# A change to a kernel

A Trainium2 kernel in Tile. Each change is traced through the code before it is run; then its result is given, and at the end why.

## The inputs

From the reference program:

~~~python
D_MODEL = 1024
BATCH = 1
SEQ = 2048
DEPTH = 1
HEAD_DIM = 64
A_Q_HEADS = 8
A_KV_HEADS = 2
A_GROUP = A_Q_HEADS // A_KV_HEADS
B_HEADS = 4
B_V_DIM = 2 * HEAD_DIM
A_Q = A_Q_HEADS * HEAD_DIM
A_KV = A_KV_HEADS * HEAD_DIM
B_QK = B_HEADS * 2 * HEAD_DIM
B_V = B_HEADS * B_V_DIM
MIX_WIDTH = A_Q + B_V
IN_WIDTH = A_Q + 2 * A_KV + 2 * B_QK + B_V
D_FF = 4 * D_MODEL
GRID_W = 64
ROPE_THETA = 10000.0
REL_BUCKETS = 32
REL_MAX_DIST = 128
Q_BLOCK = 128
EPS = 1e-6
kernel_name = "hymba_style_gqa_diffattn_encoder_layer"
_drawn_inputs = setup_inputs
def setup_inputs(seed: int = 0) -> dict:
    key = jax.random.key(seed)
    ks = jax.random.split(key, 20)
    f32 = jnp.float32
    nrm = lambda k, shape, s: jax.random.normal(k, shape, f32) * s
    return {
        "x": nrm(ks[0], (BATCH, SEQ, D_MODEL), 1.0),
        "attn_norm_g": 1.0 + nrm(ks[1], (DEPTH, D_MODEL), 0.05),
        "w_in": nrm(ks[2], (DEPTH, D_MODEL, IN_WIDTH), D_MODEL ** -0.5),
        "a_q_norm_g": 1.0 + nrm(ks[3], (DEPTH, HEAD_DIM), 0.05),
        "a_k_norm_g": 1.0 + nrm(ks[4], (DEPTH, HEAD_DIM), 0.05),
        "b_q_norm_g": 1.0 + nrm(ks[5], (DEPTH, HEAD_DIM), 0.05),
        "b_k_norm_g": 1.0 + nrm(ks[6], (DEPTH, HEAD_DIM), 0.05),
        "lambda_q1": nrm(ks[7], (DEPTH, HEAD_DIM), 0.1),
        "lambda_k1": nrm(ks[8], (DEPTH, HEAD_DIM), 0.1),
        "lambda_q2": nrm(ks[9], (DEPTH, HEAD_DIM), 0.1),
        "lambda_k2": nrm(ks[10], (DEPTH, HEAD_DIM), 0.1),
        "b_subln_g": 1.0 + nrm(ks[11], (DEPTH, B_V_DIM), 0.05),
        "rel_bias": nrm(ks[12], (REL_BUCKETS, B_HEADS), 0.5),
        "w_out": nrm(ks[13], (DEPTH, MIX_WIDTH, D_MODEL), MIX_WIDTH ** -0.5),
        "mlp_norm_g": 1.0 + nrm(ks[14], (DEPTH, D_MODEL), 0.05),
        "w_up": nrm(ks[15], (DEPTH, D_MODEL, D_FF), D_MODEL ** -0.5),
        "w_down": nrm(ks[16], (DEPTH, D_FF, D_MODEL), D_FF ** -0.5),
    }
def setup_inputs(seed=0):
    import zlib
    import numpy as np
    out = dict(_drawn_inputs(seed))
    spreads = {}
    factors = {'a_q_norm_g': 8.0,
     'a_k_norm_g': 8.0,
     'lambda_k1': 23.44,
     'lambda_q2': 31.866,
     'lambda_k2': 53.156,
     'lambda_q1': 8.0}
    for name, (base, spread) in spreads.items():
        noise = np.random.default_rng([zlib.crc32(name.encode()), seed]).standard_normal(out[name].shape)
        drawn = base * np.exp(spread * noise) if base else spread * noise
        out[name] = __import__('jax').numpy.asarray(drawn.astype(out[name].dtype))
    for name, factor in factors.items():
        out[name] = (out[name] * factor).astype(out[name].dtype)
    return out
~~~

## The kernel

This version passes the check below. Parts that the changes do not touch are left out, as marked.

~~~python
import math
from contextlib import ExitStack
import numpy as np
import concourse.bass as bass
import concourse.bacc as bacc
import concourse.tile as tile
from concourse import mybir
from concourse.bass_utils import run_bass_kernel_spmd
F32 = mybir.dt.float32
F32R = mybir.dt.float32r
AF = mybir.ActivationFunctionType
ALU = mybir.AluOpType
AX = mybir.AxisListType
PSUM = bass.MemoryType.PSUM
DRAM = bass.MemoryType.DRAM
P = 128
D = 1024
S = 2048
NT = S // P
ND = D // P
HD = 64
DFF = 4096
EPS = 1e-6
LAMBDA_INIT = 0.8 - 0.6 * math.exp(0.0)
BIGNEG = -3.0e38
GROUPS = ("A", "B0", "B1")
def w_in_columns(rows, group):
    if group == "A":
        return rows[:, 0:768]
    c0 = 0 if group == "B0" else 256
    return rows[:, 768:2304].rearrange("p (s c) -> p s c", s=3)[:, :, c0 : c0 + 256]
# ... lines 32 to 42 stand in the diff
    def pools(self, es, **fixed):
        return lambda n, b, **k: es.enter_context(self.tc.tile_pool(name=n, bufs=b, reuse_waits="tile", **fixed, **k))
    def constants(self, pool):
        nc, ap = self.nc, self.ap
        self.ident = pool.tile([P, P], F32, name="ident")
        self.dma(self.ident, ap["ident"])
        self.ones = pool.tile([P, 1], F32, name="ones")
        nc.vector.memset(self.ones, 1.0)
        self.mhalf = pool.tile([P, 16], F32, name="mhalf")
        nc.vector.memset(self.mhalf, -0.5)
        self.g_mix = pool.tile([P, 1], F32, name="g_mix")
        self.r_a = pool.tile([P, 8, NT], F32, name="r_a")
# ... lines 55 to 60 stand in the diff
        self.vb_d = pool.tile([2, S, 512], F32R, name="vb_d")
        self.va_d = pool.tile([S, P], F32, name="va_d")
        self.bias_d = pool.tile([4, 4096], F32, name="bias_d")
        self.bias_rep = pool.tile([4, P, 4096], F32, name="bias_rep")
        self.mix_d = pool.tile([D, S], F32, name="mix_d")
        self.hb_d = pool.tile([2, 4, P, 4, 512], F32, name="hb_d")
        self.ht_d = pool.tile([2, 4, P, 4, 512], F32, name="ht_d")
        self.wt_d = pool.tile([16, P, 512], F32, name="wt_d")
        self.us_d = pool.tile([7, 8, P, 16, P], F32, name="us_d")
        self.x1_d = pool.tile([S, D], F32, name="x1_d")
    def prologue(self, pool, wk, pst):
# ... lines 72 to 75 left out
        for i, n in enumerate(("lambda_q1", "lambda_k1", "lambda_q2", "lambda_k2")):
# ... lines 77 to 80 left out
        sm = pool.tile([P, 2], F32, name="sm")
        nc.vector.tensor_reduce(sm, pr, AX.X, ALU.add)
        ex = pool.tile([P, 2], F32, name="ex")
        nc.scalar.activation(ex, sm, AF.Exp)
        nc.vector.tensor_tensor(self.neglam, ex[:, 1:2], ex[:, 0:1], ALU.subtract)
        nc.vector.tensor_scalar(self.neglam, self.neglam, -LAMBDA_INIT, None, op0=ALU.add)
        top = pool.tile([P, 1], F32, name="top")
        nc.vector.tensor_reduce(top, sm, AX.X, ALU.max)
# ... lines 89 to 93 left out
        for i in range(8):
            cs = slice(i * 512, (i + 1) * 512)
            oh = wk([512], "onehot")
            self.dma(oh[0:32, :], ap["onehot"][:, cs])
            ps = pst.tile([P, 512], F32, name="pt")
            nc.tensor.matmul(ps[0:4, :], rb, oh[0:32, :], start=True, stop=True)
            fr = wk([512], "frow")
            nc.vector.tensor_copy(fr[0:4, :], ps[0:4, :])
            self.dma(self.bias_d[:, cs], fr[0:4, :])
            yield
        for h in range(4):
            for i in range(2):
                rows = slice(i * HD, (i + 1) * HD)
                self.dma(self.bias_rep[h, rows, :], self.bias_d[h : h + 1, :].broadcast_to([HD, 4096]))
                yield
    def rstd(self, pool, ss, n, scale, name):
        nc = self.nc
        ms = pool.tile([P, n], F32, name=name + "_ms")
        nc.vector.tensor_scalar(ms, ss, scale, EPS, op0=ALU.mult, op1=ALU.add)
# ... lines 113 to 128 left out
            pt = pst.tile([P, 4, P], F32, name="pt")
            for k in range(4):
                j = half * 4 + k
                nc.tensor.transpose(pt[:, k, :], xt[:, j * P : (j + 1) * P], self.ident)
            put(half, pt)
    def projections(self):
        nc, tc, ap = self.nc, self.tc, self.ap
# ... lines 136 to 141 stand in the diff
            psq = pool("psq", 2, space=PSUM)
            def wk(shape, name):
                t = wkp.tile([P, 640], F32, name=name, tag="wk")
                n = int(np.prod(shape))
                t = t[:, 0:n]
                return t.rearrange("p (a b) -> p a b", b=shape[1]) if len(shape) == 2 else t
            hs = {}
            def hidden(t):
                xt = xp.tile([P, D], F32, name="xt")
                self.dma(xt, ap["x"][0, t * P : (t + 1) * P, :])
                if t < NT - 1:
                    hi = hp.tile([P, ND, P], F32R, name="h_hi")
                    lo = hp.tile([P, ND, P], F32R, name="h_lo")
                else:
                    hi = xp.tile([P, ND, P], F32R, name="hx_hi", tag="xt")
                    lo = xp.tile([P, ND, P], F32R, name="hx_lo", tag="xt")
                sl = lambda a, half: a[:, half * 4 : half * 4 + 4, :]
                self.norm_transpose(xt, hi, sm, psh, "h", lambda half, pt: self.split(sl(hi, half), sl(lo, half), pt))
                hs[t] = hi, lo
            g_in = cst.tile([P, ND], F32, name="g_in")
            w = {}
            def weights(g, stage=None):
                w[g] = wp[g].tile([P, ND, 768], F32R, name="w_hi" + g), wp[g].tile([P, ND, 768], F32R, name="w_lo" + g)
                wh, wl = w[g]
                if stage:
                    raws = wp[GROUPS[-1]].tile([P, ND, 768], F32, name="w_raw" + g, tag=stage)
                for j in range(ND):
                    raw = raws[:, j, :] if stage else xp.tile([P, D], F32, name="xt")[:, 0:768]
                    src = w_in_columns(ap["w_in"][0, j * P : (j + 1) * P, :], g)
                    self.dma(raw if g == "A" else raw.rearrange("p (s c) -> p s c", s=3), src)
                    gj = g_in[:, j : j + 1]
                    nc.scalar.activation(wh[:, j, :], raw, AF.Copy, scale=gj)
                    nc.vector.scalar_tensor_tensor(wl[:, j, :], raw, gj, as32(wh[:, j, :]), op0=ALU.mult, op1=ALU.subtract)
                    if g == GROUPS[0] and j == ND // 2:
                        hidden(1)
            def gains():
# ... lines 178 to 180 left out
                for i, n in enumerate(("q", "k")):
# ... lines 182 to 190 left out
            def heads(t, g):
                ts = slice(t * P, (t + 1) * P)
# ... lines 193 to 197 left out
                for ps, c0, n in ((pq, 0, 512), (pv, 512, 256)):
                    for j in range(ND):
                        for k, (a, b) in enumerate(((hi, wh), (hi, wl), (lo, wh))):
                            nc.tensor.matmul(
                                ps, a[:, j, :], b[:, j, c0 : c0 + n],
                                start=(j == 0 and k == 0), stop=(j == ND - 1 and k == 2),
# ... lines 204 to 209 left out
                for ps, h0, h1 in parts:
                    nc.scalar.activation(sq[:, h0 * HD : h1 * HD], ps, AF.Square)
                ss = sm.tile([P, nh], F32, name="qss")
                nc.vector.tensor_reduce(ss, per_head(sq), AX.X, ALU.add)
                r = self.rstd(sm, ss, nh, 1.0 / HD, "qk")
                qn = wk([nh, HD], "qn")
                for ps, h0, h1 in parts:
                    rb = r[:, h0:h1].rearrange("p (h o) -> p h o", o=1).broadcast_to([P, h1 - h0, HD])
                    nc.vector.tensor_tensor(qn[:, h0:h1, :], per_head(ps), rb, ALU.mult)
                qo = wk([nh, HD], "qo")
                if isA:
                    va = sm.tile([P, P], F32, name="va")
                    nc.scalar.copy(va, pv[:, 128:256])
                    self.dma(self.va_d[ts, :], va)
                    cs = sm.tile([P, 2, HD], F32, name="cs")
                    self.dma(cs, ap["rope"][ts, :].rearrange("p (a d) -> p a d", a=2))
                    cg = sm.tile([P, 2, HD], F32, name="cg")
                    sg = sm.tile([P, 2, HD], F32, name="sg")
                    nc.gpsimd.tensor_tensor(cg, gq, cs[:, 0:1, :].broadcast_to([P, 2, HD]), ALU.mult)
                    nc.gpsimd.tensor_tensor(sg, gs, cs[:, 1:2, :].broadcast_to([P, 2, HD]), ALU.mult)
                    t2 = wk([nh, HD], "t2")
                    for i, (h0, h1) in enumerate(((0, 8), (8, 10))):
# ... lines 232 to 235 left out
                        for half in range(2):
                            b0 = half * 32
                            for part in range(2):
                                o0, i0 = b0 + part * 16, b0 + (1 - part) * 16
                                nc.vector.tensor_tensor(
                                    t2[:, h0:h1, o0 : o0 + 16], qn[:, h0:h1, i0 : i0 + 16],
                                    sg[:, i : i + 1, o0 : o0 + 16].broadcast_to([P, n, 16]), ALU.mult,
                                )
                    nc.vector.tensor_tensor(qo, qo, t2, ALU.add)
                else:
                    for i in range(2):
                        hsl = slice(4 * i, 4 * i + 4)
# ... lines 248 to 252 left out
                    for i in range(2):
                        self.dma(self.vb_d[i, ts, bi * 256 : bi * 256 + 256], vt[:, i, :])
                nb = nh // 2
                qf = qo.rearrange("p h d -> p (h d)")
                oh = op.tile([P, 5, P], F32R, name="oh")
                ol = op.tile([P, 5, P], F32R, name="ol")
                for b0 in range(0, nb, 4):
# ... lines 260 to 263 left out
                    self.split(oh[:, b0 : b0 + n, :], ol[:, b0 : b0 + n, :], pt[:, 0:n, :])
                spans = [(0, 0, 5)] if isA else [(0, 5 + 2 * bi, 2), (2, 9 + 2 * bi, 2)]
                for i, src in enumerate((oh, ol)):
                    for s0, d0, n in spans:
                        dst = self.qkT[i, d0 * P : (d0 + n) * P, ts].rearrange("(b p) t -> p b t", p=P)
                        self.dma(dst, src[:, s0 : s0 + n, :])
# ... lines 270 to 284 left out
            side = self.prologue(sm, wk, pst)
            for n, (t, g) in enumerate(items):
# ... lines 287 to 292 left out
    def attention(self):
        with ExitStack() as es:
            pool = self.pools(es)
            psc = pool("ps_sc", 3, space=PSUM)
            self.ps_score = lambda name: psc.tile([P, 512], F32, name=name, tag="score")
            self.ps_tb, self.ps_ob = pool("ps_tb", 1, space=PSUM), pool("ps_ob", 1, space=PSUM)
            self.ps_sa, self.ps_oa = pool("ps_sa", 2, space=PSUM), pool("ps_oa", 1, space=PSUM)
            self.attn, self.a_queries = [], []
# ... lines 301 to 307 stand in the diff
            step = lambda g: next(g, None)
            for n in range(16 * 32 + 40):
                for g, at in ((b_scores, 0), (a_maxima, 8)):
                    if n % 16 == at:
                        for _ in range(16):
                            step(g)
                if n % 2 == 0 and n >= 32:
# ... lines 315 to 317 left out
            for g in (a_values, b_values):
                for _ in g:
                    pass
    def b_scores(self, kp, tp, qp, sp, sm):
        nc = self.nc
        for h in range(4):
            src = self.bias_rep[h]
            T = {}
            K = [kp.tile([P, S], F32R, name="Kb") for _ in range(2)]
# ... lines 327 to 333 left out
            for qc in range(S // QB):
# ... lines 335 to 342 left out
                for qb in range(QB // P):
                    qg = qc * (QB // P) + qb
                    Pm, ls = [], []
                    for c in range(2):
                        Sm = sp.tile([P, S], F32, name="Sm")
                        mx = sm.tile([P, 4], F32, name="mx")
                        for kk in range(4):
                            ks = slice(kk * 512, kk * 512 + 512)
                            ps = self.ps_score("ps_s")
                            for i in range(2):
                                nc.tensor.matmul(
                                    ps, Q[:, c, i, qb * P : (qb + 1) * P], K[c][:, ks], start=(i == 0), stop=(i == 1)
# ... lines 355 to 357 left out
                            nc.vector.tensor_tensor_reduce(
                                out=Sm[:, ks], in0=ps, in1=T[t0][:, o - t0 : o - t0 + 512], scale=1.0, scalar=BIGNEG,
                                op0=ALU.add, op1=ALU.max, accum_out=mx[:, kk : kk + 1],
# ... lines 361 to 363 left out
                        negm = sm.tile([P, 1], F32, name="negm")
                        nc.vector.tensor_reduce(negm, mx, AX.X, ALU.max, negate=True)
                        if c == 0:
                            nc.vector.tensor_tensor(negm, negm, self.lns, ALU.add)
                        l = self.l_b[:, h, qg : qg + 1] if c == 0 else sm.tile([P, 1], F32, name="l1")
                        nc.scalar.activation(Sm, Sm, AF.Exp, bias=negm, accum_out=l)
                        Pm.append(Sm)
                        ls.append(l)
                        if c == 0:
                            yield
                    cf = sm.tile([P, 1], F32, name="cf")
# ... lines 375 to 377 left out
                    nc.gpsimd.tensor_tensor(Pm[0], Pm[0], Pm[1], ALU.add)
                    attn.append(Pm[0])
                    if qb == QB // P - 1:
                        self.attn.append((h, q0, attn))
                    yield
    def b_values(self, vp, ptp, op):
        nc = self.nc
        NQ = QB // P
        for h in range(4):
            V = [vp.tile([P, NT, P], F32R, name="Vb") for _ in range(2)]
            for i in range(2):
                self.dma(V[i], self.vb_d[i, :, h * P : (h + 1) * P].rearrange("(n p) e -> p n e", p=P))
            for qc in range(S // QB):
                hh, q0, attn = self.attn.pop(0)
                assert hh == h
                po = self.ps_ob.tile([P, QB], F32, name="po_b")
                for kp2 in range(NT // 2):
# ... lines 395 to 399 left out
                    th = ptp.tile([P, 2, QB], F32R, name="th")
                    tl = ptp.tile([P, 2, QB], F32R, name="tl")
                    self.split(th, tl, pt.rearrange("p k b q -> p k (b q)"))
                    for kk in range(2):
                        kb = kp2 * 2 + kk
                        for n, (a, b) in enumerate(((0, th), (1, th), (0, tl))):
                            nc.tensor.matmul(
                                po, V[a][:, kb, :], b[:, kk, :],
# ... lines 408 to 414 left out
    def a_maxima(self, kp, qp, sm):
        nc = self.nc
        NQ = QA // P
        for g in range(2):
# ... lines 419 to 425 left out
            for h0 in (g * 4, g * 4 + 2):
                for q0 in range(0, S, QA):
# ... lines 428 to 430 left out
                    for i, dst in ((0, Q[0:HD]), (0, Q[HD:P]), (1, Q1[0:HD])):
                        self.dma(dst, self.qkT[i, r0 : r0 + P, q0 : q0 + QA].rearrange("(c p) t -> p c t", c=2))
                    for i in range(2):
                        negms = sm.tile([P, NQ], F32, name="negma")
                        for qb in range(NQ):
                            mx = sm.tile([P, 4], F32, name="mxa")
                            for kk in range(4):
                                ps = self.ps_score("ps_m")
                                nc.tensor.matmul(
                                    ps, Q[:, i, qb * P : (qb + 1) * P], K[:, kk * 512 : kk * 512 + 512], start=True, stop=True
                                )
                                nc.vector.tensor_reduce(mx[:, kk : kk + 1], ps, AX.X, ALU.max)
                                if kk < 3:
                                    yield
                            nc.vector.tensor_reduce(negms[:, qb : qb + 1], mx, AX.X, ALU.max, negate=True)
# ... lines 446 to 453 left out
                        if i:
                            self.a_queries.append((g, h0, q0, K, K1, Q, Q1))
                        yield
    def a_values(self, pp, ap_, op, vp):
        nc = self.nc
        pending = None
        v_a = vp.tile([P, NT, P], F32, name="v_a")
        self.dma(v_a, self.va_d.rearrange("(n p) e -> p n e", p=P))
        for _ in range(4 * S // QA):
            g, h0, q0, K, K1, Q, Q1 = self.a_queries.pop(0)
            po = self.ps_oa.tile([P, QA], F32, name="po_a")
            acc = ap_.tile([P, 2, QA], F32, name="acc")
            prev = None
            for kb in range(NT):
                ks = slice(kb * P, (kb + 1) * P)
                pt = pp.tile([P, 2, QA], F32, name="pta")
                for i in range(2):
                    ps = self.ps_sa.tile([P, QA], F32, name="ps_a")
                    nc.tensor.matmul(ps, K[:, ks], Q[:, i, :], start=True, stop=False)
                    nc.tensor.matmul(ps, K1[:, ks], Q1[:, i, :], start=False, stop=True)
                    ex = nc.scalar.activation(pt[:, i, :], ps, AF.Exp)
                if kb:
                    nc.gpsimd.tensor_tensor(acc, prev if kb == 1 else acc, pt, ALU.add)
# ... lines 477 to 491 left out
                if kb == NT - 1:
                    pending = (acc, h0, q0)
# ... lines 494 to 498 left out
    def row_sums(self, acc, h0, q0):
        nc = self.nc
        NQ = QA // P
        for i in range(2):
            pl = self.ps_sa.tile([P, NQ, P], F32, name="ps_a")
            for qb in range(NQ):
                nc.tensor.transpose(pl[:, qb, :], acc[:, i, qb * P : (qb + 1) * P], self.ident)
            l = self.r_a[:, h0 + i, q0 // P : q0 // P + NQ]
            nc.vector.tensor_reduce(l, pl, AX.X, ALU.add)
        l = self.r_a[:, h0 : h0 + 2, q0 // P : q0 // P + NQ]
        nc.vector.reciprocal(l, l)
    def out_proj(self):
        nc, tc, ap = self.nc, self.tc, self.ap
        TC = 256
# ... lines 513 to 525 stand in the diff
            self.dma(gain, ap["mlp_norm_g"].rearrange("o (j p) -> p (o j)", p=P))
            for j in range(ND):
                raw = stage.tile([P, D], F32, name="wo_raw", tag="stage")
                self.dma(raw, ap["w_out"][0, j * P : (j + 1) * P, :])
                wh.append(wp[j].tile([P, D], F32R, name=f"wo_hi{j}"))
                wl.append(wp[j].tile([P, D], F32R, name=f"wo_lo{j}"))
                self.split(wh[j], wl[j], raw)
            rb = sm.tile([P, 4, NT], F32, name="rb_b", bufs=1)
            def subnorm(q):
                bs = slice(q * 4, q * 4 + 4)
                ps2 = pss.tile([P, 4, 4], F32, name="ps_ss")
                for h in range(4):
                    for c in range(2):
                        raw = mp.tile([P, TC], F32, name="m_raw")
                        t0 = q * 512 + c * TC
                        self.dma(raw, self.mix_d[(4 + h) * P : (5 + h) * P, t0 : t0 + TC])
                        sq = sm.tile([P, TC], F32, name="osq")
                        nc.scalar.activation(sq, raw, AF.Square)
# ... lines 544 to 548 left out
                lb = self.l_b[:, :, bs]
                v0, v1, wi = (sm.tile([P, 4, 4], F32, name=n) for n in ("ov0", "ov1", "owi"))
                nc.vector.scalar_tensor_tensor(v0, lb, EPS, lb, op0=ALU.mult, op1=ALU.mult)
                nc.vector.tensor_scalar(v0, v0, 1e-36, None, op0=ALU.max)
                nc.vector.scalar_tensor_tensor(v1, ps2, 1.0 / P, v0, op0=ALU.mult, op1=ALU.add)
                for h in range(4):
                    nc.gpsimd.tensor_tensor(rb[:, h, bs], v1[:, h, :], self.mhalf[:, 0:4], ALU.pow)
# ... lines 556 to 560 left out
                nc.vector.tensor_tensor(rb[:, :, bs], rb[:, :, bs], v1, ALU.mult)
            chunks = {}
            def prepare(tc_):
# ... lines 564 to 566 left out
                m2 = m2b if tc_ % 2 else m2a
                mh = m2.tile([P, ND, TC], F32R, name="m_hi")
                ml = m2.tile([P, ND, TC], F32R, name="m_lo")
                for j in range(ND):
                    raw = mp.tile([P, TC], F32, name="m_raw")
                    self.dma(raw, self.mix_d[j * P : (j + 1) * P, t0 : t0 + TC])
                    pr = psr.tile([P, NB, P], F32, name="pr")
                    prf = pr.rearrange("p a b -> p (a b)")
                    bs = slice(tc_ * NB, (tc_ + 1) * NB)
                    if j < 4:
                        re = sm.tile([P, NB, 2 * HD], F32, name="re")
                        src = self.r_a[:, 2 * j : 2 * j + 2, bs].rearrange("p h (b o) -> p h b o", o=1)
# ... lines 579 to 581 left out
                        nc.vector.tensor_tensor(raw, raw, prf, ALU.mult)
                    else:
# ... lines 584 to 586 left out
                        nc.vector.scalar_tensor_tensor(raw, raw, self.g_mix, prf, op0=ALU.mult, op1=ALU.mult)
                    self.split(mh[:, j, :], ml[:, j, :], raw)
                chunks[tc_] = mh, ml
            def block(tc_, b, before=None):
                mh, ml = chunks[tc_]
                r0 = tc_ * TC + b * P
                rows = slice(r0, r0 + P)
                xt = xp.tile([P, D], F32, name="xo")
                self.dma(xt, ap["x"][0, rows, :])
                for dh in range(2):
                    cs = slice(dh * 512, dh * 512 + 512)
                    py = psy.tile([P, 512], F32, name="py")
                    for j in range(ND):
                        for k, (a, w) in enumerate(((mh, wh), (mh, wl), (ml, wh))):
                            nc.tensor.matmul(
                                py, a[:, j, b * P : (b + 1) * P], w[j][:, cs],
                                start=(j == 0 and k == 0), stop=(j == ND - 1 and k == 2),
                            )
                    nc.vector.tensor_tensor(xt[:, cs], py, xt[:, cs], ALU.add)
# ... lines 606 to 608 left out
                hf = hp.tile([P, ND, P], F32, name="h2_f")
# ... lines 610 to 613 left out
                nc.scalar.activation(flat, xt, AF.Copy, scale=r)
                def put(half, pt):
                    sl = slice(half * 4, half * 4 + 4)
                    g = gain[:, sl].rearrange("p (j o) -> p j o", o=1).broadcast_to([P, 4, P])
                    nc.vector.tensor_tensor(hf[:, sl, :], pt, g, ALU.mult)
                self.transposes(flat, pst, put)
                c, th, s_ = r0 // 1024, (r0 // 512) % 2, (r0 // P) % 4
# ... lines 621 to 631 stand in the diff
            subnorm(1)
            prepare(0)
            for tc_ in range(8):
                if tc_ < 7:
                    prepare(tc_ + 1)
                else:
                    self.mlp_begin(early)
                if tc_ == 4:
                    self.up_load(0)
                    self.up_load(1)
                    self.B[0] = {n: self.operand(0, n) for n in self.RIGHT[:3]}
# ... lines 643 to 649 left out
    RIGHT = ("B11", "B21", "T2", "T3", "T1", "B22", "T4")
    NF = DFF // 256
    def right_sums(self, b11, b12, b21, b22, new, done):
        g = self.nc.gpsimd
        t = [new() for _ in range(3)]
        g.tensor_tensor(t[0], b12, b11, ALU.subtract)
        done(0, t[0])
        g.tensor_tensor(t[1], b22, t[0], ALU.subtract)
        done(1, t[1])
        g.tensor_tensor(t[2], b22, b12, ALU.subtract)
        done(2, t[2])
        t.append(new())
        g.tensor_tensor(t[3], b21, t[1], ALU.subtract)
# ... lines 663 to 672 stand in the diff
            self.in_place(t)
        return t
    def in_place(self, t):
        self.split(t[:, 0], t[:, 1], as32(t[:, 1]))
    ROUND = [(e, i) for lo, hi in ((0, 3), (3, 7)) for e in range(2) for i in range(lo, hi)]
    def item(self, s):
        d, r = divmod(s, 14)
        e, i = self.ROUND[r]
# ... lines 681 to 687 stand in the diff
        if n >= 2 * self.NF:
            return
        g = self.nc.gpsimd
# ... lines 691 to 697 stand in the diff
            self.ops[n] = {"A11": a11, "A12": a12, "A22": a22, "S1": x, "S2": y}
        else:
            g.tensor_tensor(x, a11, a21, ALU.subtract)
# ... lines 701 to 709 stand in the diff
            t = self.small_slot().rearrange("p h (j f) -> p h j f", f=P)
            self.split(t[:, 0], t[:, 1], self.ops[n][self.LEFT[i]])
            self.W[s] = t
    BANK = "YXYYZVY"
    def up_product(self, s):
        n, i = self.item(s)
# ... lines 716 to 723 stand in the diff
            for k, (wk, h) in enumerate(((0, 0), (0, 1), (1, 0))):
                self.nc.tensor.matmul(
                    ps, w[:, wk, j, :], b[:, h, j, :], skip_group_check=not start,
                    start=(start and j == 0 and k == 0), stop=(j == 3 and k == 2),
# ... lines 728 to 735 stand in the diff
    def mlp_first(self):
        for s in self.EARLY:
            self.up_product(s)
    def mlp_up(self, es):
# ... lines 740 to 749 stand in the diff
        todo = {}
# ... lines 751 to 757 stand in the diff
            return t
        def act(t, src):
            nc.scalar.activation(t, src, AF.Relu)
            nc.scalar.activation(t, t, AF.Square)
            return t
# ... lines 763 to 769 stand in the diff
            return t
        def after(s):
            n, i = self.item(s)
            x = val.setdefault(n, {})
            ps = self.PS[n, self.BANK[i]]
            if i in (0, 2, 3):
# ... lines 776 to 802 stand in the diff
            self.B[0][n] = self.operand(0, n, both=False)
        splits = {2: "T3", 4: "T1", 5: "B22", 6: "T4"}
        for s in range(7, 9):
            self.up_split(s)
        d = 14
        done = 14 * (self.NF - 1)
        for s in range(last + 1):
# ... lines 810 to 820 left out
            if r == 0:
                self.up_sums(n0 + 1, 1)
            elif r == 1:
                self.up_load(n0 + 2)
            elif r == 5:
                self.up_load(n0 + 3)
                self.up_sums(n0 + 2, 0)
# ... lines 828 to 833 stand in the diff
                self.B.setdefault(1, {})[name] = t
                later(s + 5, lambda t=t: self.in_place(t))
            if done <= s < last:
                self.down_early(r)
            for f in todo.pop(s, ()):
                f()
        for k in range(10, 16):
# ... lines 841 to 844 left out
    ORDER = ("B11", "B21", "B22", "T2", "T3", "T1", "T4")
    TERMS = {"B11": ("11",), "B21": ("21",), "B22": ("22",), "T2": ("00",), "T3": ("22", "12"), "T1": ("12", "11"), "T4": ("21", "00")}
    def w_down(self, blk, k, n=1):
        if blk == "00":
            return self.wt_d[k : k + n].rearrange("k p d -> p k d")
        fh, dh = int(blk[0]) - 1, int(blk[1]) - 1
        src = self.ap["w_down"][0].rearrange("(k h p) d -> h p k d", h=2, p=P)
        return src[fh, :, k : k + n, dh * 512 : dh * 512 + 512]
    def quad(self, i, k):
# ... lines 854 to 868 stand in the diff
    def fill_piece(self, i, k):
# ... lines 870 to 876 stand in the diff
        self.split(w[:, 0], w[:, 1], self.pending.pop((i, k)))
    STEPS = [(i, b) for i in range(7) for b in range(8)]
# ... lines 879 to 885 stand in the diff
        if m < len(self.STEPS):
            self.in_place(self.U[m])
    def down_early(self, r):
        if r in (3, 4, 5):
            self.u_load(r - 3)
        if r in (2, 6, 10):
            self.prepare_early({2: 0, 6: 4, 10: 8}[r])
        if r in (6, 8):
            self.u_split(r // 2 - 3)
        for k in {7: (0, 1), 8: (2,), 9: (3,), 10: (4,), 11: (5,), 12: (6,), 13: (7, 8, 9)}.get(r, ()):
            self.fill_piece(0, k)
        if r == 13:
            self.prepare_early(12)
    def mlp_down(self):
        nc, ap = self.nc, self.ap
        H = 512
        NK = DFF // 256
# ... lines 903 to 909 stand in the diff
            y12 = [keep.tile([P, H], F32, name=f"y12_{b}") for b in range(8)]
            def rows(half, b):
                t0 = (b // 4) * 1024 + half * 512 + (b % 4) * P
                return slice(t0, t0 + P)
            def plus(t, a, b, e=nc.vector):
                e.tensor_tensor(t, a, b, ALU.add)
            goes = {"B21": (0, 0), "B22": (0, 1), "T1": (1, 1), "T4": (1, 0)}
            def x1(i, b):
                n = self.ORDER[i]
# ... lines 919 to 925 stand in the diff
                return t
            def finish(i, b, ps, t):
                n = self.ORDER[i]
                store = lambda half, dh, t: (lambda: self.dma(out[0, rows(half, b), dh * H : dh * H + H], t))
                if n == "B11":
                    nc.scalar.copy(U[b], ps)
                elif n == "B22":
                    plus(y12[b], ps, t)
                elif n in ("T2", "T3"):
                    plus(U[b], ps, U[b])
                    if n == "T2":
                        plus(y12[b], y12[b], U[b], nc.gpsimd)
                else:
                    plus(t, ps, t)
                    if n == "T1":
                        plus(y12[b], ps, y12[b])
                        return [store(1, 1, t), store(0, 1, y12[b])]
# ... lines 943 to 949 stand in the diff
                nc.gpsimd.tensor_tensor(a, a, b, ALU.subtract)
                nc.gpsimd.tensor_tensor(a, c, a, ALU.subtract)
                return lambda: self.dma(self.wt_d[k], a)
            behind = []
            for m, (i, b) in enumerate(self.STEPS):
# ... lines 955 to 967 stand in the diff
                    for k in range(6, 16) if b == 7 else (b - 1,) if b else ():
                        self.fill_piece(i + 1, k)
                ps = psd.tile([P, H], F32, name="pd")
                u = self.U.pop(m)
                for k in range(NK):
                    w = self.D.pop((i, k)) if b == 7 else self.D[i, k]
                    for q, (h, g) in enumerate(((0, 0), (0, 1), (1, 0))):
                        nc.tensor.matmul(
                            ps, u[:, h, k, :], w[:, g, :], start=(k == 0 and q == 0), stop=(k == NK - 1 and q == 2)
                        )
                for f in behind:
                    f()
                behind = finish(i, b, ps, x)
            for f in behind:
                f()
    def build(self):
        tc = self.tc
        with tc.tile_pool(name="const", bufs=1) as const, tc.tile_pool(name="dram", bufs=1, space=DRAM) as dram:
            self.constants(const)
            self.dram(dram)
# ... lines 988 to 997 stand in the diff
                self.mlp_down()
def _rope_table():
    rows = np.repeat(np.arange(S // 64), 64).astype(np.float32)
    cols = np.tile(np.arange(64), S // 64).astype(np.float32)
    half = HD // 2
    inv = (np.float32(1.0) / (np.float32(10000.0) ** (np.arange(0, half, 2, dtype=np.float32) / np.float32(half)))).astype(np.float32)
    ar, ac = (rows[:, None] * inv[None, :]).astype(np.float64), (cols[:, None] * inv[None, :]).astype(np.float64)
# ... lines 1005 to 1007 left out
def _onehot():
    rel = np.arange(4096) - 2047
    n = np.abs(rel)
    large = 8 + sum((n >= e).astype(np.int64) for e in (12, 16, 23, 32, 46, 64, 91))
# ... lines 1012 to 1017 left out
def kernel(**inputs):
# ... lines 1019 to 1021 left out
    given["ident"] = np.eye(P, dtype=np.float32)
    given["rope"] = _rope_table()
    given["onehot"] = _onehot()
    for name, v in given.items():
        a = np.ascontiguousarray(v)
        arrays[f"in_{name}"] = a
        ap[name] = nc.dram_tensor(f"in_{name}", a.shape, mybir.dt.from_np(a.dtype), kind="ExternalInput").ap()
    ap["out"] = nc.dram_tensor("out_y", (1, S, D), F32, kind="ExternalOutput").ap()
# ... lines 1030 to 1033 left out
~~~

## The check

Each version is built for the chip and then run in the instruction-level simulator with its race detector on. The run must end, and the outputs must be finite and agree with the reference within bounds. A version can fail by a data race, a semaphore race, a deadlock, NaN or inf, wrong values, a read of memory that it has not written, or a refusal by the build. The simulator fills memory that was never written with NaN and refuses most reads of bytes that still belong to an earlier tile. Tile gives a tile its slot at its first write; tiles of one tag take their slots in the order in which the code first writes them, while other ready work may be reordered; a deadlock over slots is found when the kernel is built.

## Change 1, to the kernel above

~~~diff
--- before.py
+++ after.py
@@ -32,11 +32,34 @@
 QA, QB = 512, 256
 def as32(ap):
     return ap.bitcast(F32)
+class Ring:
+    def __init__(self, pool, name, n):
+        self.name, self.places, self.order, self.users = name, [], [], {}
+        self.extend(pool, n)
+    def extend(self, pool, n):
+        k = len(self.places)
+        self.places += [pool(f"{self.name}{q}", 1) for q in range(k, k + n)]
+        self.order += range(k, k + n)
+    def take(self, shape, dtype, name, kept=False):
+        q = self.order.pop(0)
+        t = self.places[q].tile(shape, dtype, name=name, tag=self.name)
+        if kept:
+            self.users[id(t)] = [t, q, 1]
+        else:
+            self.order.append(q)
+        return t
+    def hold(self, t):
+        self.users[id(t)][2] += 1
+    def free(self, t):
+        u = self.users[id(t)]
+        u[2] -= 1
+        if not u[2]:
+            del self.users[id(t)]
+            self.order.append(u[1])
 class Builder:
     def __init__(self, nc, tc, ap):
         self.nc, self.tc, self.ap = nc, tc, ap
         self.raw, self.ops, self.W, self.PS, self.B, self.U, self.D, self.pending = ({} for _ in range(8))
-        self.slots = 0
     def dma(self, out, in_):
         fix = lambda a: as32(a) if a.dtype == F32R else a
         return self.nc.sync.dma_start(fix(out), fix(in_))
@@ -55,6 +78,7 @@
         self.l_b = pool.tile([P, 4, NT], F32, name="l_b")
         self.neglam = pool.tile([P, 1], F32, name="neglam")
         self.gain = pool.tile([P, ND], F32, name="g_mlp")
+        pool.tile([P, 96], F32, name="const_pad")
         self.lns = pool.tile([P, 1], F32, name="lns")
     def dram(self, pool):
         self.qkT = pool.tile([2, 13 * P, S], F32R, name="qkT_d")
@@ -136,6 +160,7 @@
         with ExitStack() as es:
             pool = self.pools(es)
             cst, xp, hp, wkp, op, sm = pool("swc", 1), pool("sx", 3), pool("sh", 2), pool("swk", 6), pool("so", 2), pool("ssm", 2)
+            pool("spad", 1).tile([P, 48], F32, name="s_pad")
             wp = {g: pool("w" + g, 1) for g in GROUPS}
             psh = pool("psh", 2, space=PSUM)
             pst = pool("pst", 2, space=PSUM)
@@ -301,7 +326,8 @@
             values_a = pool("ap", 3), pool("aa", 2), pool("ao", 1), pool("av", 1)
             values_b = pool("bv", 3), pool("bp", 2), pool("bo", 2)
             maxima_a = pool("ak", 1), pool("aq", 2)
-            scores_b = pool("bk", 3), pool("bt", 1), pool("bq", 2), pool("bs", 6), pool("bsm", 4)
+            bs = pool("bs", 6)
+            scores_b = pool("bk", 3), pool("bt", 1), pool("bq", 2), bs, pool("bsm", 4)
             maxima_a += (pool("asm", 4),)
             b_scores, b_values = self.b_scores(*scores_b), self.b_values(*values_b)
             a_maxima, a_values = self.a_maxima(*maxima_a), self.a_values(*values_a)
@@ -513,13 +539,13 @@
         NB = TC // P
         with ExitStack() as es:
             pool = self.pools(es)
-            m2b, xp, hp, hsp, stage = pool("om_b", 1), pool("ox", 2), pool("oh", 1), pool("ohs", 3), pool("ows", 1)
-            wp = [pool(f"ow{j}", 1) for j in range(ND)]
+            m2b, xp, hp, stage = pool("om_b", 1), pool("ox", 2), pool("oh", 2), pool("ows", 1)
+            wp = {j: pool(f"ow{j}", 1) for j in reversed(range(ND))}
             small = pool("osx", 2)
             psy, pst = pool("psy", 2, space=PSUM), pool("psto", 3, space=PSUM)
             early = ExitStack()
             pool = self.pools(early)
-            mp, sm, m2a = pool("om", 6), pool("osm", 2), pool("om_a", 1)
+            m2a, mp, sm = pool("om_a", 1), pool("om", 6), pool("osm", 2)
             pss, psr = pool("psss", 1, space=PSUM), pool("psr", 2, space=PSUM)
             wh, wl = [], []
             gain = self.gain
@@ -621,11 +647,11 @@
                 ts = slice(s_ * P, s_ * P + P)
                 for dh in range(2):
                     self.dma(self.hb_d[c, 2 * dh + th, :, :, ts], hf[:, dh * 4 : dh * 4 + 4, :])
-                if th:
+                if th and not c:
                     old = stage.tile([P, 2, 4, P], F32, name="h_old", tag="stage")
                     for dh in range(2):
                         self.dma(old[:, dh], self.hb_d[c, 2 * dh, :, :, ts])
-                    new = lambda: hsp.tile([P, 4, P], F32, name="h_sum")
+                    new = lambda: self.sums.take([P, 4, P], F32, "h_sum")
                     done = lambda i, t: self.dma(self.ht_d[c, i, :, :, ts], t)
                     self.right_sums(old[:, 0], hf[:, 0:4], old[:, 1], hf[:, 4:8], new, done)
             subnorm(0)
@@ -663,10 +689,7 @@
         done(3, t[3])
     PLACE = {"B11": 0, "B12": 1, "B21": 2, "B22": 3, "T1": 0, "T2": 1, "T3": 2, "T4": 3}
     def operand(self, c, n, both=True):
-        if n in self.RIGHT[:3]:
-            t = self.first.tile([P, 2, 4, 512], F32R, name=f"hop_{n}", tag="big")
-        else:
-            t = self.big.tile([P, 2, 4, 512], F32R, name=f"hop_{n}", tag="big")
+        t = (self.first if n in self.RIGHT[:3] else self.big).take([P, 2, 4, 512], F32R, f"hop_{n}")
         src = (self.hb_d if n[0] == "B" else self.ht_d)[c, self.PLACE[n]]
         self.dma(t[:, 1], src)
         if both:
@@ -681,7 +704,7 @@
         return 2 * d + e, i
     def up_load(self, n):
         if n < 2 * self.NF:
-            self.raw[n] = self.raws.tile([P, ND, 256], F32, name="wu_raw", tag="raw")
+            self.raw[n] = self.raws.take([P, ND, 256], F32, "wu_raw")
             f = n % self.NF
             self.dma(self.raw[n], self.ap["w_up"][0, :, f * 256 : f * 256 + 256].rearrange("(j p) f -> p j f", p=P))
     def up_sums(self, n, part):
@@ -691,7 +714,7 @@
         a11, a12, a21, a22 = (
             self.raw[n][:, k * 4 : k * 4 + 4, i * P : i * P + P] for i in range(2) for k in range(2)
         )
-        x, y = (self.sums.tile([P, 4, P], F32, name="w_sum", tag="sum") for _ in range(2))
+        x, y = (self.sums.take([P, 4, P], F32, "w_sum") for _ in range(2))
         if part == 0:
             g.tensor_tensor(x, a21, a22, ALU.add)
             g.tensor_tensor(y, x, a11, ALU.subtract)
@@ -701,9 +724,7 @@
             g.tensor_tensor(y, a12, self.ops[n]["S2"], ALU.subtract)
             self.ops[n].update(S3=x, S4=y)
     def small_slot(self):
-        pool = self.wop[0] if self.slots % 9 < 7 else self.wop[1]
-        self.slots += 1
-        return pool.tile([P, 2, 512], F32R, name="w_op", tag="op")
+        return self.wop.take([P, 2, 512], F32R, "w_op")
     def up_split(self, s):
         if s < 14 * self.NF:
             n, i = self.item(s)
@@ -716,8 +737,7 @@
         kind = self.BANK[i]
         start = i in (0, 1, 4, 5)
         if start:
-            pool = self.acc[0] if (n % 2, kind) in ((0, "Y"), (0, "X"), (1, "Y")) else self.acc[1]
-            self.PS[n, kind] = pool.tile([P, 512], F32, name="ps" + kind, tag="acc")
+            self.PS[n, kind] = self.acc[n % 2, kind].tile([P, 512], F32, name="ps" + kind, tag="acc")
         ps = self.PS[n, kind]
         w, b = self.W.pop(s), self.B[n // self.NF][self.RIGHT[i]]
         for j in range(4):
@@ -728,8 +748,8 @@
                 )
     def mlp_begin(self, early):
         early.close()
-        self.wop = [self.right("uw", 7)]
-        self.acc = [self.right("psua", 3, space=PSUM)]
+        self.wop = Ring(self.right, "uw", 7)
+        self.acc = {k: self.right(f"psu{k[1]}{k[0]}", 1, space=PSUM) for k in ((0, "Y"), (0, "X"), (1, "Y"))}
         for s in range(7):
             self.up_split(s)
     EARLY = (0, 1, 3)
@@ -740,10 +760,11 @@
         nc = self.nc
         H = 512
         pool = self.pools(es)
-        vp = pool("uv", 15)
-        self.wop.append(self.right("uw2", 2))
-        self.big = self.right("uh", 4)
-        self.acc.append(pool("psub", 5, space=PSUM))
+        vp = Ring(pool, "uv", 15)
+        self.wop.extend(self.right, 2)
+        self.big = Ring(self.right, "uh", 4)
+        for k in ((1, "X"), (0, "Z"), (0, "V"), (1, "Z"), (1, "V")):
+            self.acc[k] = pool(f"psu{k[1]}{k[0]}", 1, space=PSUM)
         es.enter_context(self.tc.manual_schedule())
         val = {}
         last = 14 * self.NF - 1
@@ -751,7 +772,7 @@
         def later(s, f):
             todo.setdefault(s, []).append(f)
         def v(name):
-            return vp.tile([P, H], F32, name=name, tag="v")
+            return vp.take([P, H], F32, name, kept=True)
         def add(name, a, b):
             t = v(name)
             nc.vector.tensor_tensor(t, a, b, ALU.add)
@@ -763,7 +784,10 @@
         def store(s, n, name, t):
             c, f = divmod(n, self.NF)
             dst = self.us_d[self.LEFT.index(name), c * 4 : c * 4 + 4, :, f, :].rearrange("b p t -> p b t")
-            later(s, lambda: self.dma(dst, t.rearrange("p (b t) -> p b t", t=P)))
+            def f():
+                self.dma(dst, t.rearrange("p (b t) -> p b t", t=P))
+                vp.free(t)
+            later(s, f)
         def sub(a, b, op=ALU.subtract):
             t = v("us")
             nc.gpsimd.tensor_tensor(t, a, b, op)
@@ -776,27 +800,59 @@
                 x[i] = v("uy")
                 nc.scalar.copy(x[i], ps)
             elif i == 1:
-                t = add("c11", ps, x.pop(0))
+                t = add("c11", ps, x[0])
+                vp.free(x.pop(0))
                 x["a11"] = act(t, t)
+                vp.hold(t)
                 store(s + 2, n, "A11", t)
             elif i == 4:
-                t = add("c22", ps, x.pop(3))
-                x["z"] = add("z", ps, x.pop(2))
+                t = add("c22", ps, x[3])
+                vp.free(x.pop(3))
+                x["z"] = add("z", ps, x[2])
+                vp.free(x.pop(2))
                 x["a22"] = act(t, t)
+                vp.hold(t)
                 store(s + 2, n, "A22", t)
             elif i == 5:
-                a21 = add("c12", ps, x.pop("z"))
+                a21 = add("c12", ps, x["z"])
+                vp.free(x.pop("z"))
                 act(a21, a21)
                 s1 = sub(a21, x["a22"], ALU.add)
                 s3 = sub(x["a11"], a21)
                 x["s2"] = sub(s1, x["a11"])
+                vp.hold(x["s2"])
+                for t in (a21, x["a11"], x["a22"]):
+                    vp.free(t)
                 for name, t in (("S1", s1), ("S3", s3), ("S2", x["s2"])):
                     store(s + 4, n, name, t)
             else:
                 a12 = act(v("c21"), ps)
+                vp.hold(a12)
                 store(s + 2, n, "A12", a12)
                 store(s + 5, n, "S4", sub(a12, x["s2"]))
+                vp.free(a12)
+                vp.free(x["s2"])
                 del val[n]
+        def late_sums(s, s_):
+            ts = slice(s_ * P, s_ * P + P)
+            b = [vp.take([P, 4, P], F32, "h_old", kept=True) for _ in range(4)]
+            for i, t in enumerate(b):
+                self.dma(t, self.hb_d[1, i, :, :, ts])
+            def f():
+                t = []
+                def new():
+                    t.append(vp.take([P, 4, P], F32, "h_sum", kept=True))
+                    return t[-1]
+                self.right_sums(*b, new, lambda i, t: None)
+                def g():
+                    for i in range(4):
+                        self.dma(self.ht_d[1, i, :, :, ts], t[i])
+                    for x in t:
+                        vp.free(x)
+                later(s + 6, g)
+                for x in b:
+                    vp.free(x)
+            later(s + 3, f)
         for s in self.EARLY:
             after(s)
         for n in self.RIGHT[3:]:
@@ -828,6 +884,8 @@
                 self.up_sums(n0 + 2, 1)
             elif r == 8:
                 self.up_sums(n0 + 3, 0)
+            if r == 5 and 1 <= s // d <= 4:
+                late_sums(s, s // d - 1)
             if n == self.NF - 1:
                 name = self.RIGHT[i]
                 t = self.operand(1, name, both=False)
@@ -854,15 +912,15 @@
         return (16 * i + k) % 24 >= 8
     def prepare_piece(self, i, k):
         terms = self.TERMS[self.ORDER[i]]
-        a = self.da.tile([P, 512], F32, name="wd_a")
+        a = self.da.take([P, 512], F32, "wd_a")
         self.dma(a, self.w_down(terms[0], k)[:, 0])
         if len(terms) > 1:
-            b = self.db.tile([P, 512], F32, name="wd_b")
+            b = self.db.take([P, 512], F32, "wd_b")
             self.dma(b, self.w_down(terms[1], k)[:, 0])
             self.nc.gpsimd.tensor_tensor(a, a, b, ALU.subtract)
         self.pending[i, k] = a
     def prepare_early(self, k):
-        t = self.raws.tile([P, 4, 512], F32, name="wd_raw", tag="raw")
+        t = self.raws.take([P, 4, 512], F32, "wd_raw")
         self.dma(t, self.w_down(self.TERMS[self.ORDER[0]][0], k, 4))
         for q in range(4):
             self.pending[0, k + q] = t[:, q, :]
@@ -870,7 +928,7 @@
         if not self.quad(i, k):
             self.D[i, k] = self.small_slot()
         elif k % 4 == 0:
-            t = self.big.tile([P, 2, 4, 512], F32R, name="wd_q", tag="big")
+            t = self.big.take([P, 2, 4, 512], F32R, "wd_q")
             for q in range(4):
                 self.D[i, k + q] = t[:, :, q, :]
         w = self.D[i, k]
@@ -879,7 +937,7 @@
     def u_load(self, m):
         if m < len(self.STEPS):
             i, b = self.STEPS[m]
-            t = self.first.tile([P, 2, 4, 512], F32R, name="u_op", tag="big")
+            t = self.first.take([P, 2, 4, 512], F32R, "u_op")
             self.U[m] = t.rearrange("p h a (k t) -> p h (a k) t", t=P)
             self.dma(self.U[m][:, 1], self.us_d[self.RIGHT.index(self.ORDER[i]), b])
     def u_split(self, m):
@@ -903,7 +961,7 @@
         out = ap["out"]
         with ExitStack() as es:
             pool = self.pools(es)
-            self.da, self.db, keep, xp = pool("dra", 7), pool("drb", 2), pool("dk", 1), pool("dx", 4)
+            self.da, self.db, keep, xp = Ring(pool, "dra", 7), Ring(pool, "drb", 2), pool("dk", 1), Ring(pool, "dx", 4)
             psd = pool("psd", 4, space=PSUM)
             es.enter_context(self.tc.manual_schedule())
             U = [keep.tile([P, H], F32, name=f"U{b}") for b in range(8)]
@@ -919,7 +977,7 @@
                 if n not in goes:
                     return None
                 half, dh = goes[n]
-                t = xp.tile([P, H], F32, name="x1")
+                t = xp.take([P, H], F32, "x1")
                 self.dma(t, self.x1_d[rows(half, b), dh * H : dh * H + H])
                 if n != "B22":
                     plus(t, t, U[b], nc.gpsimd)
@@ -943,7 +1001,7 @@
                     return [store(*goes[n], t)]
                 return []
             def t2(k):
-                a, b, c = self.da.tile([P, H], F32, name="wd_a"), *(self.db.tile([P, H], F32, name="wd_b") for _ in range(2))
+                a, b, c = self.da.take([P, H], F32, "wd_a"), *(self.db.take([P, H], F32, "wd_b") for _ in range(2))
                 self.dma(a, self.w_down("12", k)[:, 0])
                 self.dma(b, self.w_down("11", k)[:, 0])
                 self.dma(c, self.w_down("22", k)[:, 0])
@@ -955,13 +1013,14 @@
                 x = x1(i, b)
                 if m:
                     self.u_load(m + 2)
-                if m < 16:
-                    behind.append(t2(m))
                 if i < 6:
                     for k in (6, 7) if b == 6 else (b,) if b < 6 else ():
                         self.prepare_piece(i + 1, k)
-                    for k in {5: (8, 9, 10), 6: (11, 12), 7: (13, 14, 15)}.get(b, ()):
+                    sums = len(self.TERMS[self.ORDER[i + 1]]) > 1
+                    for k in ({5: (8, 9, 10), 6: (11, 12), 7: (13, 14, 15)} if sums else {7: range(8, 16)}).get(b, ()):
                         self.prepare_piece(i + 1, k)
+                if m < 16:
+                    behind.append(t2(m))
                 if m:
                     self.u_split(m + 1)
                 if i < 6:
@@ -988,10 +1047,10 @@
             self.projections()
             self.attention()
             with ExitStack() as keep, ExitStack() as es:
-                self.first = self.pools(keep)("uf", 3)
+                self.first = Ring(self.pools(keep), "uf", 3)
                 self.right = self.pools(keep, side="right")
                 pool = self.pools(es)
-                self.raws, self.sums = pool("uraw", 2), pool("usum", 6)
+                self.raws, self.sums = Ring(pool, "uraw", 2), Ring(pool, "usum", 6)
                 self.out_proj()
                 self.mlp_up(es)
                 es.close()
~~~

### Trace

1. Hunks in order.
 - `Ring`: one `bufs=1` pool per place, chosen at `take()`; `kept=True` holds a place until `free`.
 - `const_pad` 384 B and `s_pad` 192 B, neither written.
 - Attention: pool `bs` opens earlier.
 - `out_proj`: `hsp` goes, `oh` gets 2 bufs, `ow{j}` and the early pools open in another order, and `h_sum` comes from `sums` for `c == 0` only.
 - `operand`, `up_load`, `up_sums` and `small_slot` use Rings.
 - PSUM: one single-bank pool per key `(n % 2, kind)`.
 - `mlp_up`: `vp` is a kept Ring of 15 with `hold`/`free`; `late_sums` makes `ht_d[1]`.
 - `mlp_down`: Rings `dra` 7, `drb` 2, `dx` 4; single-term pieces 8..15 move to b=7; `t2(m)` moves behind the prepares.

2. PSUM banks. `BANK = "YXYYZVY"` opens a bank at i = 0, 1, 4, 5. `mlp_begin` makes (0,Y), (0,X), (1,Y). EARLY s = 0, 1, 3 are (n0,i0), (n0,i1), (n1,i0), so the keys exist. The other five come in `mlp_up`, for a total of 8. The old pools of 3 and 5 took their keys in this same order. Y of n is last read after i=6 (r=9), and n+2 opens it at the next r=0. In `mlp_down` 3 right banks plus `psd` 4 give 7. No bank is shared.

3. `wop` after `extend`. Seven takes leave order [0..6], then 7 and 8 are appended. Split 7 takes place 0 and split 8 takes place 1; W[0] and W[1] were consumed by the early products. Split 9 takes place 2, where W[2] still waits for product 2. The old code gave split 9 a free place. Does this close a cycle?
 - The printed pre-splits of 7 and 8 suggest split s+8 at trip s, from s = 1 on (lines 810 to 820 are left out). Split 9 waits for product 2, which needs W[2] and the read of bank Y by `after(0)`, both earlier.
 - Split 10 takes place 3, and W[3] is consumed. Split 11 waits for product 4, which needs W[4] and B21 and opens bank (1,X).
 - Split 12 waits for product 5, which needs `after(3)`, issued before the loop.
 - Split 13, at s=5, waits for product 6, which needs `after(2)` and T3; T3's split is keyed to 2 in `splits`.
 - Splits 14 and 15 take the new places 7 and 8. Split 16 takes place 0 from W[7], so the lag is 9 from then on.
 PE never needs a later split to run these products, so the waits are acyclic.

4. Does the builder take a first write that stands before the old tile's last reader in code? The unchanged part of `mlp_down` does that for double-term pieces: 6..12 fill seven `dra` buffers at b=7, and 13..15 are written before the fills of 6..8. Engine streams therefore advance separately. The argument of step 3 holds on that footing.

5. `vp` with 15 places: can `self.order.pop(0)` meet an empty list? Carried into a steady round are S4 of e0, and S1, S3, S2, A12, S4 of e1: 6 places.
 - r0: 7, then 6. r1: 7, then 5. r2: 6, then 3. r3: 4. r4: 5, then 3. r5: 4, and `late_sums` adds 4, giving 8.
 - r6: 9. r7: peak 10, ends at 9. r8: c12, s1, s3, s2 with z freed reach 12; freeing a21 and a11 leaves 10. The deferred `f` takes 4, giving 14, then frees 4, giving 10.
 - r9: 12, then 11 after A22's store. r10: 12. r11: peak 13, then A12 and the four sums go, leaving 7.
 The peak is 14, with one place spare.

6. Counts of `hold` and `free`. a11 and a22 have 2 each: their store and i=5. a21 has 1. s2 has 2: its store and i=6. a12 has 2. S1, S3 and S4 have 1, freed by the store. `users` keeps the tile, so `id(t)` cannot be reused. Each `free` stands after the last emitted reader, for instance `self.dma(...)` before `vp.free(t)`.

7. `late_sums`. It runs at s = 19, 33, 47, 61, with `s_` 0..3, and writes `ht_d[1]` at s+6, the last at 67. `operand(1, ...)` first runs with n = 15, at s = 98+3. `hb_d` index 2*dh+th makes 0..3 equal b11, b12, b21, b22, as the argument list of `right_sums` wants, and PLACE agrees. `hb_d[1]` was written in `out_proj`. Shape [P,4,P] is 2048 B, equal to [P,512]. GpSimd touches only SBUF here, as it must. The loads run at r5 and the sums at r8, joined through the tiles, so the data exists.

8. `sums` in `out_proj`. Four blocks (th=1, c=0) take 16 places; the `w_sum` takes follow in code after tc_=4. Inside one `right_sums`, t[1] is needed at t[3], with six places. It holds.

9. `dra` at m=7 (next group B21, single term). Takes number: step b<6 uses 2b, 2b+1; step 6 uses 12, 13, 14; step 7 uses 15..22 for pieces 8..15 and 23 for `t2(7)`.
 - Piece 12 lies on take 12's place (piece 6, filled later in step 7). Piece 13 lies on piece 7, piece 14 on `t2(6)`, whose store was emitted at the end of step 6, piece 15 on piece 8, `t2(7)` on piece 9.
 - Fills 6 and 7 use a quad already taken. Fill 8 takes the ninth small slot. Fill 9 waits for matmul (0,7) at k=0, which needs U[7] (loaded at m=5) and D of group 0, nothing behind the stalled SP queue.
 At m=15, fill 8 takes a quad released by matmul (1,7), whose x1 load and U load stand earlier. At m=23, pieces 13..15 wait on fills 6..8. There is no cycle. With `t2` first the SP order would differ, but no data does.

10. `wt_d`: `t2(15)` stores at the end of step 15, and `w_down("00", 0)` is read from m=16 on. `first`: load m+2 reuses the place of m-1. `raws`: quad 8 at r10 follows fills 0..3 (r7..r9), and quad 12 at r13 follows fill 7. These lags equal the buffer counts.

11. Space in `mlp_up`, near the limit: uf 49152, uraw 16384, usum 12288, uv 30720, uw 36864, uh 65536, sum 210944. Constants padded to 32 B: 512+32+64+32+512+256+32+32+384+32 = 1888. The total is 212832, against about 208 KiB: hardly anything is free. In `out_proj` `oh` adds 4096 B while `hsp` frees 6144 B. The projection total cannot be formed from the printed lines.

12. Weighing. Every Ring keeps the old FIFO lag except the `wop` transient, and that is acyclic. Riskiest new access: split 9 into W[2]'s place, closed by product 2 depending only on `after(0)` and earlier writes. Residual doubt lies in the hidden loop lines and in the thin space margin. The forecast is a pass.

Verdict before the run: it passes the check (chance of passing: 82 in 100).

### Result

The version passed the check.

## Why change 1 passed

A near version deadlocked:

~~~text
DeadlockException: Deadlock detected!
Tile wd_a_25979 (needed by I-25980, InstDMACopy from kernel.py::65) is waiting for a slot of tag 'dra' of pool 'dra1' (bufs=1); all of that tag's slots are held by wd_a_25959.
If the tiles on a line above must be live at the same time, raise bufs= for their tag or give some of them another tag.
  line 1089, in kernel: with tile.TileContext(nc, schedule_with_timeline_sim=True) as tc:
~~~

From that version to this one:

~~~diff
--- before.py
+++ after.py
@@ -1014,6 +1014,4 @@
                 if m:
                     self.u_load(m + 2)
-                if m < 16:
-                    behind.append(t2(m))
                 if i < 6:
                     for k in (6, 7) if b == 6 else (b,) if b < 6 else ():
@@ -1022,4 +1020,6 @@
                     for k in ({5: (8, 9, 10), 6: (11, 12), 7: (13, 14, 15)} if sums else {7: range(8, 16)}).get(b, ()):
                         self.prepare_piece(i + 1, k)
+                if m < 16:
+                    behind.append(t2(m))
                 if m:
                     self.u_split(m + 1)
~~~

The easiest place to break is `dra`: seven places, each reused seven takes later, with all its loads issued on `nc.sync`. At m=7 the next group, B21, has one term, so `{7: range(8, 16)}` takes eight tiles at once.

The near version ran `behind.append(t2(m))` first. Counting takes from 0, `t2(7)` is then take 15, on `dra1`, and pieces 8..15 are takes 16..23. Piece 14 is take 22, also `dra1`. Its load needs the tile of `t2(7)`, whose last reader is `self.dma(self.wt_d[k], a)`. That store is issued on the same sync queue only at `for f in behind`, after piece 14's load. The message fits: if each tile and instruction takes one id, `wd_a_25959` is that tile and `wd_a_25979` with `I-25980` is piece 14 with its load.

Here the append stands after the prepares. Pieces 8..15 are takes 15..22. Piece 14, take 21, meets take 14, `t2(6)`, whose store was issued at the end of step 6. Pieces 12, 13 and 15 meet pieces 6, 7 and 8, which the fills release. `t2(7)`, take 23, meets piece 9, whose fill waits only for matmul (0,7) to free a small slot.

The rule, that under `manual_schedule()` a queue cannot pass a load waiting for a store behind it, follows from the code's order and the message. The Tile build found the cycle.

On a chip. No chip run of this version is shown, and a pass in the simulator leaves that open.

The trace in hindsight. The forecast was right. Step 9 decided it: its take numbers recount correctly, and it names the store of `t2(6)` that protects piece 14. Its last sentence is false in effect: "With `t2` first the SP order would differ, but no data does." That order deadlocks, as the near version shows, because piece 14 then meets `t2(7)`. Step 12 is false: "Every Ring keeps the old FIFO lag except the `wop` transient". `vp` takes with `kept=True` and returns places in order of `free`. Step 12 also names split 9 as the riskiest access, where the `dra` order was. The peak of 14 in step 5 and the 212832 bytes of step 11 recount correctly. Steps 3, 5 and 9 leaned on left-out loop lines. The pass settles the doubts over those lines and over the space margin.

To carry over. When the takes of a ring without kept places are reordered or batched on one DMA queue under `manual_schedule()`, number the takes modulo the ring's size and check that a reused place's last reader on that same queue, above all a deferred store, is issued before the load that waits for it, and that a last reader on another engine waits for nothing behind that load.
